# A change to a kernel

A Trainium2 kernel in raw Bass. Each change is traced through the code before it is run; then its result is given, and at the end why.

## The inputs

From the reference program:

~~~python
D_MODEL = 1024
BATCH = 1
SEQ = 512
DEPTH = 1
CHUNK = 64
N_HEADS = 8
HEAD_DIM = 64
D_ATTN = N_HEADS * HEAD_DIM
LEFT_CHUNKS = 8
BAND = (LEFT_CHUNKS + 1) * CHUNK
REL_CLIP = 128
N_REL = 2 * REL_CLIP + 1
D_CONV = D_MODEL // 2
CONV_W = 31
N_BRANCH = 2
D_IN = 2 * D_CONV + 3 * D_ATTN + N_BRANCH * D_MODEL
PEER_HEADS = 8
PEER_NKEYS = 128
PEER_N = PEER_NKEYS * PEER_NKEYS
PEER_DQ = 256
PEER_DH = PEER_DQ // 2
PEER_TOPK = 16
PEER_BLOCK = 128
EPS = 1e-6
NEG_INF = -1e30
kernel_name = 'hybrid_conv_chunkattn_peer_adaln'
_drawn_inputs = setup_inputs
def setup_inputs(seed: int = 0) -> dict:
    key = jax.random.key(seed)
    ks = jax.random.split(key, 24)
    f32 = jnp.float32
    def nrm(k, shape, scale):
        return jax.random.normal(k, shape, f32) * scale
    L, D = DEPTH, D_MODEL
    return {
        'x': nrm(ks[0], (BATCH, SEQ, D), 1.0),
        'c': nrm(ks[1], (BATCH, D), 1.0),
        'w_ada': nrm(ks[2], (L, D, 6 * D), 0.5 * D ** -0.5),
        'b_ada': nrm(ks[3], (L, 6 * D), 0.02),
        'norm1_g': 1.0 + nrm(ks[4], (L, D), 0.1),
        'norm2_g': 1.0 + nrm(ks[5], (L, D), 0.1),
        'w_in': nrm(ks[6], (L, D, D_IN), D ** -0.5),
        'conv_dw': nrm(ks[7], (L, CONV_W, D_CONV), CONV_W ** -0.5),
        'conv_b': nrm(ks[8], (L, D_CONV), 0.02),
        'conv_ln_g': 1.0 + nrm(ks[9], (L, D_CONV), 0.1),
        'conv_ln_b': nrm(ks[10], (L, D_CONV), 0.02),
        'w_conv_out': nrm(ks[11], (L, D_CONV, D), D_CONV ** -0.5),
        'q_norm_g': 1.0 + nrm(ks[12], (L, HEAD_DIM), 0.1),
        'k_norm_g': 1.0 + nrm(ks[13], (L, HEAD_DIM), 0.1),
        'rel_bias': nrm(ks[14], (L, N_HEADS, N_REL), 0.5),
        'w_attn_out': nrm(ks[15], (L, D_ATTN, D), D_ATTN ** -0.5),
        'w_out': nrm(ks[16], (L, D, D), D ** -0.5),
        'peer_wq': nrm(ks[17], (L, D, PEER_HEADS * PEER_DQ), D ** -0.5),
        'peer_keys': nrm(ks[18], (L, PEER_HEADS, 2, PEER_NKEYS, PEER_DH), PEER_DH ** -0.5),
        'peer_u': nrm(ks[19], (L, PEER_N, D), D ** -0.5),
        'peer_v': nrm(ks[20], (L, PEER_N, D), PEER_HEADS ** -0.5),
    }
def setup_inputs(seed=0):
    import zlib
    import numpy as np
    out = dict(_drawn_inputs(seed))
    spreads = {}
    factors = {'b_ada': 4.096,
     'norm1_g': 4.14,
     'norm2_g': 2.697,
     'conv_b': 8.0,
     'conv_ln_g': 4.216,
     'conv_ln_b': 23.077,
     'q_norm_g': 8.0,
     'k_norm_g': 8.0,
     'rel_bias': 4.995}
    for name, (base, spread) in spreads.items():
        noise = np.random.default_rng([zlib.crc32(name.encode()), seed]).standard_normal(out[name].shape)
        drawn = base * np.exp(spread * noise) if base else spread * noise
        out[name] = __import__('jax').numpy.asarray(drawn.astype(out[name].dtype))
    for name, factor in factors.items():
        out[name] = (out[name] * factor).astype(out[name].dtype)
    return out
~~~

## The kernel

This version passes the check below. Parts that the changes do not touch are left out, as marked.

~~~python
from contextlib import ExitStack
import numpy as np
import concourse.bass as bass
from concourse import mybir
ACT = mybir.ActivationFunctionType
ALU = mybir.AluOpType
AX = mybir.AxisListType
F32 = mybir.dt.float32
F32R = mybir.dt.float32r
U32 = mybir.dt.uint32
BF16 = mybir.dt.bfloat16
F16 = mybir.dt.float16
P = 128
T = 512
D = 1024
DC = D // P
TT = T // P
# ... lines 18 to 22 left out
CC = 4
# ... lines 24 to 35 left out
PAR_COLS = _at
GLU0, QK0, V0, MIX0 = 0, 8, 16, 20
# ... lines 38 to 93 left out
assert DOT_LAPS % 2 == 1
C_RING = 8
ADA = 6 * DC
# ... lines 97 to 103 stand in the diff
    return 2 * pair + r % 2, r // 2
def block_program(nc, w_front, w_sh, w_ada, c_d, par_d, const_d, selt_d, x_d, toep_d, keys_d, u_d, v_d, u_rows_d, g_d, a_d, x2_d, cond_d, out_d):
    ctx = ExitStack()
    with ctx:
        def sb(name, shape, dt=F32):
            return ctx.enter_context(nc.sbuf_tensor("sb_" + name, shape, dt))
        def sem(name):
            return ctx.enter_context(nc.semaphore(name))
        w_hi = sb("w_hi", [P, RING, 1024], F32R)
# ... lines 113 to 120 stand in the diff
        par = sb("par", [P, PAR_COLS])
        const = sb("const", [P, 5 * P])
        ones = sb("ones", [P, P])[:, :]
        htok = sb("htok", [P, D])
        selt = htok[0:16, :]
        mod = sb("mod", [P, ADA])
        small = sb("small", [P, 160])
        scr = sb("scr", [P, 13952])
# ... lines 129 to 135 left out
        def at(off, shape):
            n = int(np.prod(shape))
            v = scr[:, off:off + n]
            if len(shape) == 2:
                return v.rearrange("p (a b) -> p a b", b=shape[1])
            if len(shape) == 3:
                return v.rearrange("p (a b c) -> p a b c", b=shape[1], c=shape[2])
            return v
# ... lines 144 to 147 left out
        toep = at(6272, [2, T])
        toeps = [toep[:, 0, :], toep[:, 1, :], htok[:, 0:T], htok[:, T:2 * T]]
        r1 = 7296
        ada = at(r1, [4, 1024])
        ada2 = at(0, [2, 1024])
        cond2 = at(6272, [1024])
        pt = at(r1, [2, TT, T])
        gate = at(r1, [DC, T])
# ... lines 156 to 166 stand in the diff
        tmp = at(12928, [2, T])
        y_add, y_sq = tmp[:, 0, :], tmp[:, 1, :]
        scores = at(0, [TT, 2 * PH, NKEY])
        keys = at(8192, [2 * PH, NKEY])
        qf = at(10240, [2, T])
        wf = wide[:, :, :].rearrange("p a b -> p (a b)")
# ... lines 173 to 226 left out
        def lap_used(lap):
            if isinstance(lap, int) and lap >= DOT_LAPS:
                return EARLY_DOTS + DOT_LAPS * (2 * PICKS_LAP) + (lap - DOT_LAPS) * PICKS_LAP
# ... lines 230 to 236 stand in the diff
        par_in = sem("par_in")
        ones_ok = sem("ones_ok")
        x_in = [sem(f"x_in{i}") for i in range(2)]
        selt_in = sem("selt_in")
        sh_in = [sem(f"sh_in{i}") for i in range(DC)]
        condc_in = sem("condc_in")
# ... lines 243 to 255 stand in the diff
        keys_in = sem("keys_in")
        old_in = [sem(f"old_in{i}") for i in range(2)]
        new_in = [sem(f"new_in{i}") for i in range(2)]
# ... lines 259 to 262 left out
        w_round = sem("w_round")
        w_split = sem("w_split")
        w_used = sem("w_used")
        cond_ok = sem("cond_ok")
        cond_out = sem("cond_out")
        cond2_in = sem("cond2_in")
# ... lines 269 to 274 stand in the diff
        ms_ok = sem("ms_ok")
        rt_early = sem("rt_early")
        rt_ok = sem("rt_ok")
        a_pre = sem("a_pre")
        a_hi = sem("a_hi")
        a_lo = sem("a_lo")
# ... lines 281 to 335 left out
        t3_ok = sem("t3_ok")
        fin_ok = sem("fin_ok")
        def sums_read(n):
# ... lines 339 to 345 stand in the diff
                kind = MIX[n - MIX0]
                return (m_ok, kind[1] + 1) if kind[0] == "out" else (sig_ok, CC + 2 * kind[1] + kind[2] + 1)
# ... lines 348 to 350 left out
        def _(sp):
            for i in range(2):
                half = slice(i * DC // 2, (i + 1) * DC // 2)
                sp.dma_start(x[:, half, :], x_d[half].rearrange("c p t -> p c t")).then_inc(x_in[i], 16)
            def load(n, slot, src):
                if not isinstance(n, int) or n >= RING:
                    sp.wait_ge(w_split, n - RING + 1)
                return sp.dma_start(stage[:, slot, :], src.rearrange("a p n -> p (a n)"))
# ... lines 359 to 385 stand in the diff
                    load(turn * RING + slot, slot, w_front[bass.ds(turn * RING + slot, 1)]).then_inc(w_in[slot], 16)
            with sp.Fori(0, G_FIRST // RING) as turn:
                for slot in range(RING):
                    load(turn * RING + (FRONT + slot), slot, u_d[bass.ds(turn * RING + slot, 1)]).then_inc(w_in[slot], 16)
            def gate_write(part):
                sp.wait_ge(g_cp, (part + 1) * (TB // 4))
                sp.dma_start(g_d[:, :, part:part + 1, :].rearrange("a p n m -> p a (n m)"),
# ... lines 393 to 399 left out
            def tile_free(lap, first):
                if not first:
                    sp.wait_ge(c_mul, lap * (2 * LAP) - 2 * LAP)
            def old_g(lap, s, first=False):
                tile_free(lap, first)
                sp.dma_start(tiles[s][0], g_d[bass.ds(lap, 1)].rearrange("a p n m -> p (a n m)")).then_inc(old_in[s], 16)
# ... lines 406 to 409 left out
            def old_a(lap, s, first=False):
                tile_free(lap, first)
                for i in range(2):
                    sp.wait_ge(a_out[i], lap * (16 * LAP // 2) + 16 * LAP // 2)
                sp.dma_start(a_old[s], a_d[bass.ds(lap * LAP, LAP)].rearrange("a p t -> p a t")).then_inc(at_in[s], 16)
            def lap_loads(lap, s, first=False, last=False):
# ... lines 416 to 418 left out
                for k in range(LAP):
# ... lines 420 to 425 left out
                    if first and k == 0:
                        for i in range(2):
                            sp.wait_ge(gw_out[i], 16 * ND // TB // 2)
# ... lines 429 to 433 left out
                    if k == 1 and last:
                        sp.wait_ge(c_mul, 2 * LAP * (LAPS - 1))
                        sp.wait_ge(x2_out, 16)
                        sp.dma_start(xend, x2_d.rearrange("c p t -> p c t")).then_inc(x2_in, 16)
# ... lines 438 to 443 left out
            for m in range(DC):
                sp.wait_ge(fin_ok, m + 1)
                sp.dma_start(out_d[m], xend[:, m, :]).then_inc(out_in[m % 2], 16)
            for i in range(2):
                sp.wait_ge(out_in[i], 16 * DC // 2)
        @block.gpsimd
# ... lines 450 to 456 stand in the diff
                    pool.wait_ge(qkn_ok, DC)
                elif h >= 4:
                    pool.wait_ge(sb_ok, PAIR * (h // 2 - 1))
                pool.dma_start(toeps[h % 4], toep_d[:, h, :]).then_inc(toep_in[h % 2], 16)
                pool.wait_ge(toep_in[h % 2], 16 * (h // 2 + 1))
                nc.gpsimd.memset(toeps[h % 4][0:CHUNK, T - CHUNK:T], MASKED).then_inc(msk_ok, 1)
            pool.wait_ge(o_ok, HEADS * TT)
            pool.wait_ge(cond_out, 16)
            pool.dma_start(cond2, cond_d.to_broadcast([P, D])).then_inc(cond2_in, 16)
            for n in range(ADA_FIRST, ADA):
                if n >= ADA_FIRST + 2:
                    pool.wait_ge(ada_used, n - 1 - SH_ROW)
                pool.dma_start(ada2[:, n % 2, :], w_ada[n - SH_ROW]).then_inc(ada2_in[n % 2], 16)
            pool.wait_ge(m_ok, DC)
            pool.dma_start(keys[:, :, :], keys_d).then_inc(keys_in, 16)
            def split_unit(n, slot):
                pool.wait_ge(w_round, n + 1)
                if isinstance(n, int):
                    pool.wait_ge(w_split, n)
                else:
                    pool.nop(nofuse=True)
                nc.gpsimd.tensor_tensor(w_lo[:, slot, :], stage[:, slot, :], w_hi[:, slot, :].bitcast(F32),
                                        ALU.subtract).then_inc(w_split, 1)
# ... lines 480 to 511 left out
        def round_unit(act, n, slot):
            act.wait_ge(w_in[slot], 16 * (n // RING + 1) if isinstance(n, int) else n[1])
            nn = n if isinstance(n, int) else n[0]
            if not isinstance(n, int) or n >= RING:
                act.wait_ge(w_used, nn - RING + 1)
            nc.scalar.activation(w_hi[:, slot, :], stage[:, slot, :], ACT.Copy).then_inc(w_round, 1)
        @block.scalar
        def _(act):
            act.dma_start(cond_row, c_d).then_inc(condr_in, 16)
            act.dma_start(cond_col, c_d.rearrange("o (p k) -> (o p) k", k=DC)).then_inc(condc_in, 16)
            act.wait_ge(condc_in, 16)
            nc.scalar.activation(cond_col, cond_col, ACT.Silu).then_inc(condc_ok, 1)
            act.wait_ge(condb_ok, 2)
            for half in range(2):
                nc.scalar.activation(cond[:, half * 512:half * 512 + 512], UB[half][:, :], ACT.Silu).then_inc(cond_ok, 1)
            squares = 0
            def square(src, used):
                nonlocal squares
                if used > 0:
# ... lines 531 to 560 stand in the diff
                nc.scalar.activation(act_hi[:, m, :], wide[:, m, :], ACT.Copy).then_inc(a_hi, 1)
                hi += 1
            for m in range(DC):
                act.wait_ge(mod_ok, m + 1)
# ... lines 565 to 571 stand in the diff
                act.wait_ge(w_used, n + 1)
                if n < QK0:
# ... lines 574 to 578 left out
                elif n < V0:
                    nc.scalar.activation(wide[:, n - QK0, :], pb, ACT.Copy).then_inc(qk_ok, 1)
# ... lines 581 to 585 left out
            act.wait_ge(ms_ok, 2)
            nc.scalar.activation(rstd[0:16, :], rstd[0:16, :], ACT.Sqrt).then_inc(rt_ok, 1)
            act.wait_ge(cond_out, 16)
            for tt in range(TT):
# ... lines 590 to 593 left out
                nc.scalar.activation(vtok[:, tt, :], UB[tt][:, :], ACT.Copy).then_inc(v_ok, 1)
            for s in range(HEADS * TT + LAG + 1):
                if s < HEADS * TT:
                    act.wait_ge(sb_ok, s + 1)
                    nc.scalar.activation(sc(s), sc(s), ACT.Exp,
                                         bias=small[:, 120 + s % 8:121 + s % 8],
                                         accum_out=small[:, 128 + s % 8:129 + s % 8]).then_inc(e_ok, 1)
# ... lines 601 to 603 left out
                if 0 <= r < HEADS * TT:
# ... lines 605 to 609 left out
                    nc.scalar.activation(pt[:, h % 2, 0:q + 1, q * P:(q + 1) * P],
                                         UB[r % 2][:, 0:n].rearrange("p (b q) -> p b q", q=P),
                                         ACT.Copy).then_inc(pt_ok, 1)
# ... lines 613 to 618 left out
            nc.scalar.activation(mix_hi[:, CC + 3, :], UB[3][:, :], ACT.Copy).then_inc(a_hi, 1)
            hi += 1
            def mix_evac(n):
                kind = MIX[n - MIX0]
                if kind[0] == "gate":
                    _, m, br = kind
                    act.wait_ge(w_used, n + 1)
                    nc.scalar.activation(gate[:, m, :] if br else wide[:, m, :], UB[n % 4][:, :], ACT.Sigmoid).then_inc(sig_ok, 1)
            for n in range(MIX0, WOUT0):
                if n == Y_SQ:
                    act.wait_ge(ms_ok, 4)
                    nc.scalar.activation(rstd, rstd, ACT.Sqrt).then_inc(rt_ok, 1)
# ... lines 631 to 639 left out
                if n == Y_OUT - 2:
                    for i in range(CC):
                        act.wait_ge(y_nrm, i + 1)
                        nc.scalar.activation(y[:, i, :], y[:, i, :], ACT.Silu, scale=col("ln_g", i),
                                             bias=col("ln_b", i)).then_inc(y_act, 1)
                        act.wait_ge(y_act, i + 1)
                        nc.scalar.activation(mix_hi[:, i, :], y[:, i, :], ACT.Copy).then_inc(a_hi, 1)
                        hi += 1
            def merged_round(m):
# ... lines 649 to 652 left out
                nc.scalar.activation(act_hi[:, m, :], wide[:, m, :], ACT.Copy).then_inc(a_hi, 1)
                hi += 1
            for m in range(DC):
                merged_round(m)
            for n in range(WOUT0, WQ0):
# ... lines 658 to 669 stand in the diff
                    half = int(m == DC - 1)
                    act.wait_ge(ht_ok, 4 * half + 4)
                    nc.scalar.activation(htok[:, half * 512:half * 512 + 512], XB[half][:, :], ACT.Copy).then_inc(ht_cp, 1)
            def wq_evac(c):
# ... lines 674 to 677 left out
                nc.scalar.activation(qf[:, c % 2, :], UB[n % 4][:, :], ACT.Copy).then_inc(qf_ok, 1)
            def ks_evac(c):
                act.wait_ge(ks_ok, c + 1)
                nc.scalar.activation(scores[:, :, c, :], XB[c % 2][:, :].rearrange("p (t k) -> p t k", t=TT),
                                     ACT.Copy).then_inc(sc_ok, 1)
# ... lines 683 to 691 left out
            nc.scalar.activation(rank_of.rearrange("p (r c) -> p r c", c=P),
                                 iota16.rearrange("p (r o) -> p r o", o=1).to_broadcast([P, TOPK, P]),
                                 ACT.Copy).then_inc(ro_ok, 1)
# ... lines 695 to 787 left out
            for half in range(2):
                for tt in (0, 2):
                    act.wait_ge(o_sum, half * DT + tt + 1)
                    nc.scalar.activation(oend[:, tt, half * 512:half * 512 + 512], bank[half * DT + tt][:, :],
                                         ACT.Copy).then_inc(o_cp[tt], 1)
        @block.vector
        def _(dve):
# ... lines 795 to 803 left out
            def split_unit(n, slot):
                dve.wait_ge(w_round, n + 1)
                nc.vector.tensor_tensor(w_lo[:, slot, :], stage[:, slot, :], w_hi[:, slot, :].bitcast(F32),
                                        ALU.subtract).then_inc(w_split, 1)
            lo = 0
            def lo_part(dst, src, hi_ap):
                nonlocal lo
                dve.wait_ge(a_hi, lo + 1)
                nc.vector.tensor_tensor(dst, src, hi_ap.bitcast(F32), ALU.subtract).then_inc(a_lo, 1)
                lo += 1
            def ada_unit(n, src, by, arrived, value):
                dve.wait_ge(arrived, value)
                nc.vector.tensor_tensor_reduce(src, src, by, 1.0, 0.0, ALU.mult, ALU.add,
                                               mod[:, n:n + 1]).then_inc(ada_used, 1)
            def ada_rest(n):
                if n == ADA_FIRST:
                    dve.wait_ge(cond2_in, 16)
                ada_unit(n, ada2[:, n % 2, :], cond2, ada2_in[n % 2], 16 * ((n - ADA_FIRST) // 2 + 1))
            nc.vector.memset(ones, 1.0).then_inc(ones_ok, 1)
# ... lines 823 to 838 stand in the diff
            def norm_scale(width):
                count["ms"] = count.get("ms", 0) + 1
# ... lines 841 to 856 stand in the diff
                ada_first(DC + m)
                dve.wait_ge(ada_used, ADA_ORDER.index(DC + m) + 1)
                nc.vector.scalar_tensor_tensor(out=small[:, 8 + m:9 + m], in0=mod[:, DC + m:DC + m + 1],
                                               scalar=small[:, 48 + m:49 + m], in1=col("g1", m),
                                               op0=ALU.add, op1=ALU.mult).then_inc(mod_ok, 1)
            def shift_col(m):
# ... lines 863 to 891 stand in the diff
                    w, i = k2 // 2, 2 * pair + k2 % 2
                    src, wt = u[:, i, w:w + T], col("dw", i * TAPS + w)
                    if w == 0:
                        dve.wait_ge(u_ok, i + 1)
                        dve.wait_ge(msk_ok, 1)
                        ins = nc.vector.tensor_scalar(y[:, i, :], src, wt, col("conv_b", i), ALU.mult, ALU.add)
# ... lines 898 to 903 left out
            done = 0
            for n in range(MIX0):
                if QUAD - 2 <= n <= V0:
                    split_unit(n + 2, (n + 2) % RING)
                if n == V0:
                    done = conv(done, 7)
                    split_unit(n + 3, (n + 3) % RING)
                j = n - 1
                if 0 <= j < QK0 and j % 2 == 1:
                    i = j // 2
                    dve.wait_ge(w_used, j + 1)
                    dve.wait_ge(sig_ok, i + 1)
# ... lines 916 to 922 stand in the diff
                    dve.wait_ge(rt_ok, 2)
                    nc.vector.reciprocal(rstd[0:16, :], rstd[0:16, :]).then_inc(ms_ok, 1)
                if n > V0:
                    for m in range((n - V0 - 1) * 3, min((n - V0) * 3, 8)):
                        dve.wait_ge(rb_ok, m + 1)
                        dve.wait_ge(qk_ok, m + 1)
                        nc.vector.scalar_tensor_tensor(out=wide[:, m, :], in0=wide[:, m, :],
                                                       scalar=small[:, 40:41] if m < 4 else col("kg"),
                                                       in1=XB[m % 2][:, :], op0=ALU.mult, op1=ALU.mult
                                                       ).then_inc(qkn_ok, 1)
                        done = conv(done, (4, 3, 2, 3, 3, 2, 3, 2)[m])
                if 4 <= n <= V0:
                    done = conv(done, 6 if n < V0 else 5)
            def o_lo(pair):
                nonlocal lo
                dve.wait_ge(a_hi, lo + 1)
                nc.vector.tensor_tensor(mix_lo[:, CC + pair, :], UB[2 + pair % 2][:, :],
                                        mix_hi[:, CC + pair, :].bitcast(F32), ALU.subtract).then_inc(a_lo, 1)
                lo += 1
            for s in range(HEADS * TT + 4):
# ... lines 943 to 947 left out
                if s < HEADS * TT:
# ... lines 949 to 957 left out
                    nc.vector.tensor_scalar(small[:, 120 + s % 8:121 + s % 8], small[:, 112 + s % 8:113 + s % 8], -1.0,
                                            None, ALU.mult).then_inc(sb_ok, 1)
                if 0 <= r < HEADS * TT:
                    dve.wait_ge(ri_ok, r + 1)
                    nc.vector.tensor_scalar(sc(r), sc(r), small[:, 136 + r % 8:137 + r % 8],
                                            None, ALU.mult).then_inc(p_ok, 1)
                if s >= PAIR + 11 and (s - 11) % PAIR == 0:
                    o_lo((s - 11) // PAIR - 1)
            def merge(m):
                n = MIX0 + MIX.index(("out", m))
                dve.wait_ge(w_used, n + 1)
                dve.wait_ge(sig_ok, CC + 2 * m + 2)
# ... lines 970 to 972 left out
                nc.vector.tensor_tensor(wide[:, m, :], wide[:, m, :], gate[:, m, :], ALU.add).then_inc(m_ok, 1)
            split_unit(MIX0, MIX0 % RING)
            done = conv(done, 4)
# ... lines 976 to 979 left out
            for n in range(MIX0, Y_SUM):
                split_unit(n + 3, (n + 3) % RING)
                done = conv(done, 6)
# ... lines 983 to 985 left out
            dve.wait_ge(tap_ok, CC * TAPS)
            for i in range(1, CC):
                if i > 1:
                    dve.wait_ge(ys_ok, i - 1)
                nc.vector.tensor_tensor(y_add, y[:, 0, :] if i == 1 else y_add, y[:, i, :], ALU.add).then_inc(ys_ok, 1)
            dve.wait_ge(y_sum, 1)
            link(nc.vector.tensor_scalar(rstd, XB[0][:, :], 1.0 / 512, None, ALU.mult))
# ... lines 993 to 1004 stand in the diff
            for n in range(Y_SQ + 3, Y_OUT + 1):
                split_unit(n, n % RING)
# ... lines 1007 to 1009 left out
            for i in range(CC):
                lo_part(mix_lo[:, i, :], y[:, i, :], mix_hi[:, i, :])
            split_unit(Y_OUT + 1, (Y_OUT + 1) % RING)
# ... lines 1013 to 1027 left out
            dve.wait_ge(ada_used, n1 - SH_ROW)
# ... lines 1029 to 1032 left out
            for n in range(WOUT0, WQ0 + 1):
                if n < WQ0:
                    split_unit(n + 2, (n + 2) % RING)
                    ada_rest(ADA_FIRST + n - MIX0)
                m = n - 1 - WOUT0
                if m >= 0:
                    dve.wait_ge(w_used, n)
                    nc.vector.scalar_tensor_tensor(out=x[:, m, :], in0=UB[(n - 1) % 4][:, :],
# ... lines 1041 to 1051 stand in the diff
                    normal(m)
                if m >= 2:
                    lo_part(act_lo[:, m - 2, :], wide[:, m - 2, :], act_hi[:, m - 2, :])
            def first_level(tt, h):
                if h == 0 and tt == 0:
                    dve.wait_ge(a_lo, lo)
# ... lines 1058 to 1109 left out
            def indices(tt, piece):
# ... lines 1111 to 1140 left out
                if part < 2 and rest == 3:
                    if tt >= 1 and part == 0:
                        dve.wait_ge(ijt_ok, tt)
                    sums = eights[:, part, :, :].rearrange("p r k -> p (r k)")
# ... lines 1145 to 1191 left out
            def hot_batch(it, n, first):
# ... lines 1193 to 1196 left out
                parts = bw[:, it % 2, n, :, :].rearrange("p m (a o b) -> p (m a) o b", o=1, b=2)
# ... lines 1198 to 1256 left out
            def lap_ops(j, off, dots=True, last=False):
# ... lines 1258 to 1262 left out
                def add(k):
                    n = 4 * (k // 2) + 2 + k % 2 if dots else k
                    before = n - 1 if k % 2 or not dots else n - 3
                    if isinstance(lap, int) and lap == 0 and k == 0:
                        seen = None
                    elif isinstance(lap, int) and lap == DOT_LAPS and k == 0:
                        seen = lap_used(lap)
                    else:
                        seen = lap_used(lap) + (before + 1)
# ... lines 1272 to 1307 left out
            for half in range(2):
                dve.wait_ge(o_sum, half * DT + 2)
                nc.vector.tensor_copy(oend[:, 1, half * 512:half * 512 + 512], bank[half * DT + 1][:, :]).then_inc(o_cp[1], 1)
                if half == 0:
                    dve.wait_ge(x2_in, 16)
                for m in range(half * DC // 2, (half + 1) * DC // 2):
                    dve.wait_ge(t3_ok, m + 1)
                    nc.vector.scalar_tensor_tensor(out=xend[:, m, :], in0=bank[(m + 6) % 8][:, :],
                                                   scalar=mod[:, 5 * DC + m:5 * DC + m + 1], in1=xend[:, m, :],
                                                   op0=ALU.mult, op1=ALU.add).then_inc(fin_ok, 1)
        @block.tensor
        def _(pe):
            sums = 0
            def sum_squares(m, n, lhs=None, out=None):
                nonlocal sums
                pe.wait_ge(sq_ok, sums + 1)
                nc.tensor.matmul(STAT[:, :] if out is None else out, ones if lhs is None else lhs,
                                 sq[:, sums % 2, :], start=(m == 0), stop=(m == n - 1)).then_inc(sq_used, 1)
                sums += 1
            def product(out, slot, dcs, rhs_hi, rhs_lo, col0=0, inside=None):
                for i, dc in enumerate(dcs):
# ... lines 1329 to 1331 left out
                    nc.tensor.matmul(out, w_hi[:, slot, w], rhs_hi[:, dc, :], start=(i == 0), stop=False)
                    nc.tensor.matmul(out, w_hi[:, slot, w], rhs_lo[:, dc, :], start=False, stop=False)
                    last = nc.tensor.matmul(out, w_lo[:, slot, w], rhs_hi[:, dc, :], start=False,
                                            stop=(i == len(dcs) - 1))
                return last
            def unit(n, inside=None):
                pe.wait_ge(w_split, n + 1)
                if n >= 4:
# ... lines 1340 to 1348 stand in the diff
                            pe.wait_ge(*sums_read(j - 4))
                    out = UB[j % 4][:, :]
                    nc.tensor.matmul(out, w_hi[:, j % RING, w], act_hi[:, dc, :], start=(dc == 0), stop=False)
                    nc.tensor.matmul(out, w_hi[:, j % RING, w], act_lo[:, dc, :], start=False, stop=False)
# ... lines 1353 to 1369 stand in the diff
                last.then_inc(sq_used, DC)
            def norm_spread(k):
                for tt in range(TT):
                    pe.wait_ge(dg_ok, k * TT + tt + 1)
# ... lines 1374 to 1385 stand in the diff
                    nc.tensor.matmul(IDLE[k][:, :], lhs, rhs, start=True, stop=True)
            pe.wait_ge(ones_ok, 1)
            pe.wait_ge(condr_in, 16)
            for half in range(2):
                nc.tensor.matmul(UB[half][:, :], ones[0:1, :], cond_row[:, half * 512:half * 512 + 512], start=True, stop=True
# ... lines 1391 to 1412 stand in the diff
                    sum_squares(n - 1 - QK0, DC, sel[:, n - 1 - QK0, :], STAT[0:16, :])
            sum_squares(DC - 1, DC, sel[:, DC - 1, :], STAT[0:16, :])
            pe.wait_ge(selt_in, 16)
            pe.wait_ge(par_in, 32)
            pe.wait_ge(w_split, MIX0 - 1)
            def spread(m):
                if m == 0:
                    pe.wait_ge(ms_ok, 3)
# ... lines 1421 to 1433 left out
            for tt in range(TT):
                pe.wait_ge(*sums_read(V0 - 4 + tt))
                t = slice(tt * P, (tt + 1) * P)
                if tt == 0:
                    v_part(tt, slice(0, RING - 1))
                    pe.wait_ge(w_split, MIX0)
                    v_part(tt, slice(RING - 1, RING)).then_inc(v_sum, 1)
# ... lines 1441 to 1499 left out
            def mix_unit(n):
                kind = MIX[n - MIX0]
                if kind[0] == "gate":
                    if n - MIX0 < 4 and n % 4 >= 2:
                        pe.wait_ge(a_lo, DC + CC)
# ... lines 1505 to 1507 left out
                pe.wait_ge(w_split, n + 1)
# ... lines 1509 to 1511 left out
                if m == 0:
                    pe.wait_ge(a_lo, DC + 2 * CC)
                product(UB[n % 4][:, :], n % RING, range(CC), mix_hi, mix_lo)
                product(XB[m % 2][:, :], n % RING, range(CC, 2 * CC), mix_hi, mix_lo).then_inc(w_used, 1)
            for n in range(MIX0, Y_SUM):
                mix_unit(n)
            pe.wait_ge(ys_ok, CC - 1)
            nc.tensor.matmul(XB[0][:, :], ones, y_add, start=True, stop=True).then_inc(y_sum, 1)
            unit(Y_SUM)
            def y_squares():
                pe.wait_ge(yq_ok, CC - 1)
                nc.tensor.matmul(STAT[:, :], ones, y_sq, start=True, stop=True).then_inc(sq_used, CC)
            unit(Y_SQ, inside=y_squares)
            sums += CC
            for n in range(Y_SQ + 1, WOUT0):
                mix_unit(n)
            merged_lo = DC + 2 * CC
            for dc in range(DC):
                chunk(WOUT0, 2, dc, merged_lo)
# ... lines 1531 to 1537 stand in the diff
            h2_lo = merged_lo + DC
            def key_scores(c):
# ... lines 1540 to 1562 left out
            def slab(t, per, b):
                q = t * per + b
                pe.wait_ge(w_split, q + (FRONT + 1))
# ... lines 1566 to 1684 left out
def layouts(i):
# ... lines 1686 to 1701 left out
    w_ada = w["w_ada"][0].T.reshape(ADA, P, D)
    dw = w["conv_dw"][0].reshape(TAPS, CC, P).transpose(2, 1, 0).reshape(P, CC * TAPS)
    par = np.concatenate([cols(w["b_ada"][0]), cols(w["norm1_g"][0]), cols(w["norm2_g"][0]), dw,
                          cols(w["conv_b"][0]), cols(w["conv_ln_g"][0]), cols(w["conv_ln_b"][0]),
                          np.tile(w["q_norm_g"][0], 2)[:, None], np.tile(w["k_norm_g"][0], 2)[:, None]], axis=1)
    const = np.zeros((P, 5 * P), np.float32)
# ... lines 1708 to 1743 left out
~~~

## The check

Each version is built for the chip and then run in the instruction-level simulator with its race detector on. The run must end, and the outputs must be finite and agree with the reference within bounds. A version can fail by a data race, a semaphore race, a deadlock, NaN or inf, wrong values, a read of memory that it has not written, or a refusal by the build. The simulator fills memory that was never written with NaN and refuses most reads of bytes that still belong to an earlier tile. The race detector takes semaphore waits and drains, with what follows from them, as order. Queue order serves between TensorE's matmuls and transposes, except in the row-tile case below; on another engine it does not order a compute instruction's write after an earlier compute instruction's read, whatever the distance. It also counts as data races, when nothing orders them, two engines on one PSUM bank and 32-partition quadrant, reads included; two matmuls from different row tiles of one tiling mode into one bank and quadrant; and two Pool instructions in which different Q7 cores both read or both write the same 16 partitions, the cores being counted from each operand's start partition. A wait on an engine's compute instruction covers its earlier compute instructions. Most reads of SBUF or PSUM bytes last written under another tensor's name are refused, padding included.

## Change 1, to the kernel above

~~~diff
--- before.py
+++ after.py
@@ -97,7 +97,11 @@
 ADA_FIRST = 2 * DC
 SH_ROW = 4
 QUAD = 4
-ADA_ORDER = (8, 4, 9, 10, 5, 11, 6, 12, 7, 13, 14, 15)
+POOL_FIRST_UNITS = (2, 3)
+CHUNKS = ([(0, 0), (1, 0)], [(0, 1), (1, 1), (2, 0)],
+          [(0, 2), (1, 2), (2, 1), (2, 2), (3, 0), (3, 1), (3, 2)]) + tuple([(n, dc) for n in range(QUAD)] for dc in range(3, DC))
+VECTOR_SQUARES = (1, 2, 3, 5, 7)
+ADA_ORDER = (8, 9, 10, 11, 4, 12, 5, 13, 6, 14, 7, 15)
 assert sorted(ADA_ORDER) == list(range(SH_ROW, ADA_FIRST))
 def att(s):
     pair, r = divmod(s, PAIR)
@@ -113,8 +117,10 @@
         w_lo = sb("w_lo", [P, RING, 1024], F32R)
         act_hi = sb("act_hi", [P, DC, T], F32R)
         act_lo = sb("act_lo", [P, DC, T], F32R)
+        mix_at = nc.sbuf_base
         mix_hi = sb("mix_hi", [P, DC, T], F32R)
         mix_lo = sb("mix_lo", [P, DC, T], F32R)
+        spare = nc.alloc_sbuf_tensor_at("sb_spare", [P, 2 * DC * T], F32, offset=mix_at)
         stage = sb("stage", [P, RING, 1024])
         x = sb("x", [P, DC, T])
         wide = sb("wide", [P, DC, T])
@@ -156,11 +162,15 @@
         sq = at(11392, [2, T])
         rstd = at(12416, [T])
         cond = at(0, [1024])
-        sqsum = (at(1024, [T]), at(10240, [T]))
+        sqsum = at(10240, [T])
+        factors = at(1024, [T])
         sh_w = at(2176, [DC, SH_ROW * P])
-        sh_row = scr[0:1, 1536:1536 + SH_ROW * P]
         cond_row = scr[0:1, 12928:12928 + D]
         cond_col = small[:, 24:24 + DC]
+        def ada_col(n):
+            if n < 4:
+                return ada[:, n, :]
+            return spare[:, (n - 4) * D:(n - 3) * D]
         def sc(s):
             h, q = att(s)
             return at(11392 + h % 2 * (TT * (TT + 1) // 2 * P) + q * (q + 1) // 2 * P, [(q + 1) * P])
@@ -230,7 +240,7 @@
             return lap * (2 * PICKS_LAP) + EARLY_DOTS
         bank = [ctx.enter_context(nc.psum_tensor(f"bank{b}", [P, 512], F32)) for b in range(8)]
         SB = bank[0:4]
-        SHR, SHC = bank[0], bank[2]
+        SHC = bank[2]
         IDLE = bank[3], bank[0], bank[7]
         STAT, XB = bank[1], (bank[2], bank[3])
         UB = bank[4:8]
@@ -243,13 +253,14 @@
         condc_ok = sem("condc_ok")
         condr_in = sem("condr_in")
         condb_ok = sem("condb_ok")
-        sh_sum = sem("sh_sum")
-        sh_cp = sem("sh_cp")
         shm_ok = sem("shm_ok")
         dg_ok = sem("dg_ok")
         nb_ok = sem("nb_ok")
         shc_ok = sem("shc_ok")
-        ada_in = [sem(f"ada_in{i}") for i in range(4)]
+        ada_in = [sem(f"ada_in{i}") for i in range(ADA_FIRST - SH_ROW)]
+        sx_act = sem("sx_act")
+        sx_dve = sem("sx_dve")
+        nf_ok = sem("nf_ok")
         ada2_in = [sem(f"ada2_in{i}") for i in range(2)]
         w_in = [sem(f"w_in{i}") for i in range(RING)]
         toep_in = [sem(f"toep_in{i}") for i in range(2)]
@@ -269,6 +280,7 @@
         ada_used = sem("ada_used")
         mod_ok = sem("mod_ok")
         n_pre = sem("n_pre")
+        np_ok = sem("np_ok")
         sq_ok = sem("sq_ok")
         sa_ok = sem("sa_ok")
         sq_used = sem("sq_used")
@@ -339,7 +351,7 @@
             if n < QK0:
                 return (sig_ok if n % 2 == 0 else u_ok), n // 2 + 1
             if n < V0:
-                return sq_ok, DC + n - QK0 + 1
+                return sq_ok, n - QK0 + 1
             if n < MIX0:
                 return v_ok, n - V0 + 1
             if n < WOUT0:
@@ -359,27 +371,20 @@
             def sh_load(k):
                 sp.dma_start(sh_w[:, k, :], w_sh[k]).then_inc(sh_in[k], 16)
             def ada_load(n):
-                if n >= 4:
-                    sp.wait_ge(ada_used, n - 3)
-                sp.dma_start(ada[:, n % 4, :], w_ada[n]).then_inc(ada_in[n % 4], 16)
+                sp.dma_start(ada_col(n), w_ada[n]).then_inc(ada_in[n], 16)
             def front_load(n):
                 load(n, n, w_front[n:n + 1]).then_inc(w_in[n], 16)
+            sp.dma_start(par[:, :], par_d).then_inc(par_in, 16)
+            sp.dma_start(const[:, :], const_d).then_inc(par_in, 16)
             ada_load(0)
-            sh_load(0)
-            sh_load(1)
-            sp.dma_start(const[:, :], const_d).then_inc(par_in, 16)
-            sp.dma_start(par[:, :], par_d).then_inc(par_in, 16)
-            sh_load(2)
-            sh_load(3)
-            ada_load(1)
-            ada_load(2)
-            for k in range(4, DC):
+            for k in range(DC):
                 sh_load(k)
             front_load(0)
             front_load(1)
+            ada_load(1)
             front_load(2)
             front_load(3)
-            for n in range(3, ADA_FIRST - SH_ROW):
+            for n in range(2, ADA_FIRST - SH_ROW):
                 ada_load(n)
             with sp.Fori(1, FRONT // RING) as turn:
                 for slot in range(RING):
@@ -450,7 +455,16 @@
         def _(pool):
             pool.wait_ge(cond_ok, 2)
             pool.dma_start(cond_d, cond[0:1, :]).then_inc(cond_out, 16)
-            pool.wait_ge(sh_cp, 1)
+            pool.wait_ge(nf_ok, 1)
+            for m in range(2, DC):
+                if m == DC - 1:
+                    for n in POOL_FIRST_UNITS:
+                        pool.wait_ge(w_round, n + 1)
+                        pool.wait_ge(w_split, n)
+                        nc.gpsimd.tensor_tensor(w_lo[:, n, :], stage[:, n, :], w_hi[:, n, :].bitcast(F32),
+                                                ALU.subtract).then_inc(w_split, 1)
+                nc.gpsimd.tensor_tensor(wide[:, m, :], x[:, m, :], factors, ALU.mult).then_inc(np_ok, 1)
+            pool.wait_ge(shm_ok, 1)
             nc.gpsimd.memset(u[:, :, 0:TAPS - 1], 0.0).then_inc(msk_ok, 1)
             for h in range(HEADS):
                 if h in (2, 3):
@@ -531,30 +545,31 @@
                     act.wait_ge(sq_used, used)
                 nc.scalar.activation(sq[:, squares % 2, :], src, ACT.Square).then_inc(sq_ok, 1)
                 squares += 1
-            def norm_square(m, k):
+            def norm_square(m):
                 if m >= 2:
-                    act.wait_ge(sa_ok, k * (DC - 2) + max(m - 2, 1))
+                    act.wait_ge(sa_ok, max(m - 2, 1))
                 square(x[:, m, :], squares - 1 if m < 2 else 0)
             for m in range(DC):
                 if m % (DC // 2) == 0:
                     act.wait_ge(x_in[m // (DC // 2)], 16)
-                norm_square(m, 0)
+                if m not in VECTOR_SQUARES:
+                    nc.scalar.activation(wide[:, m, :], x[:, m, :], ACT.Square).then_inc(sx_act, 1)
             act.wait_ge(ones_ok, 2)
             nc.scalar.activation(small[:, 42:43], ones[:, 0:1], ACT.Sqrt).then_inc(rt_early, 1)
-            def token_roots(n):
+            def token_roots(n, sums):
                 act.wait_ge(ms_ok, n)
-                nc.scalar.activation(small[:, 32:32 + TT], small[:, 32:32 + TT], ACT.Sqrt, scale=1.0 / D, bias=small[:, 41:42]
+                nc.scalar.activation(small[:, 32:32 + TT], sums, ACT.Sqrt, scale=1.0 / D, bias=small[:, 41:42]
                                      ).then_inc(rt_ok, 1)
-            token_roots(1)
-            for n in range(2):
-                round_unit(act, n, n)
-            act.wait_ge(sh_sum, 1)
-            nc.scalar.activation(sh_row, SHR[0:1, 0:SH_ROW * P], ACT.Copy).then_inc(sh_cp, 1)
-            round_unit(act, 2, 2)
+            token_roots(1, STAT[:, 0:TT])
+            act.wait_ge(n_pre, 2)
+            nc.scalar.activation(factors, STAT[:, :], ACT.Copy).then_inc(nf_ok, 1)
             hi = 0
             def norm_chunk(m, done, scale, shift):
                 nonlocal hi
-                act.wait_ge(n_pre, done + m + 1)
+                if done or m < 2:
+                    act.wait_ge(n_pre, (2 if done else 0) + m + 1)
+                else:
+                    act.wait_ge(np_ok, m - 1)
                 nc.scalar.activation(wide[:, m, :], wide[:, m, :], ACT.Identity, scale=scale, bias=shift
                                      ).then_inc(a_pre, 1)
                 act.wait_ge(a_pre, done + m + 1)
@@ -565,7 +580,11 @@
                 act.wait_ge(shc_ok, max(m, SH_ROW) + 1)
                 norm_chunk(m, 0, small[:, 8 + m:9 + m], mod[:, m:m + 1])
                 if m == 0:
-                    round_unit(act, QUAD - 1, QUAD - 1)
+                    round_unit(act, 0, 0)
+                    round_unit(act, 1, 1)
+                if m == 1:
+                    round_unit(act, 2, 2)
+                    round_unit(act, 3, 3)
                     act.dma_start(selt, selt_d).then_inc(selt_in, 16)
             def evac(n):
                 pb = UB[n % 4][:, :]
@@ -658,12 +677,12 @@
                 m = n - WOUT0 - 1
                 if m >= 0:
                     act.wait_ge(x2_ok, m + 1)
-                    norm_square(m, 1)
+                    norm_square(m)
                 round_unit(act, n + 3, (n + 3) % RING)
             nc.scalar.activation(small[:, 43:44], ones[:, 0:1], ACT.Sqrt).then_inc(rt_early, 1)
             act.wait_ge(x2_ok, DC)
-            norm_square(DC - 1, 1)
-            token_roots(5)
+            norm_square(DC - 1)
+            token_roots(5, small[:, 32:32 + TT])
             for m in range(DC):
                 norm_chunk(m, DC, small[:, 16 + m:17 + m], mod[:, 3 * DC + m:3 * DC + m + 1])
                 if m in (5, DC - 1):
@@ -823,16 +842,16 @@
             nc.vector.memset(small[:, 41:42], EPS).then_inc(ones_ok, 1)
             def ada_first(c):
                 n = ADA_ORDER.index(c)
-                ada_unit(c, ada[:, n % 4, :], cond, ada_in[n % 4], 16 * (n // 4 + 1))
-            def add_squares(m, k):
-                seen = k * (DC - 2) + m - 1
-                dve.wait_ge(sq_ok, k * (2 * DC + CC) + m + 1)
+                ada_unit(c, ada_col(n), cond, ada_in[n], 16)
+            def add_squares(m):
+                dve.wait_ge(sq_ok, DC + CC + m + 1)
                 if m >= 2:
-                    dve.wait_ge(sa_ok, seen)
-                nc.vector.tensor_tensor(sqsum[k], sq[:, 0, :] if m == 1 else sqsum[k], sq[:, m % 2, :], ALU.add
+                    dve.wait_ge(sa_ok, m - 1)
+                nc.vector.tensor_tensor(sqsum, sq[:, 0, :] if m == 1 else sqsum, sq[:, m % 2, :], ALU.add
                                         ).then_inc(sa_ok, 1)
-            for m in range(1, DC - 1):
-                add_squares(m, 0)
+            for m in VECTOR_SQUARES:
+                dve.wait_ge(x_in[m // (DC // 2)], 16)
+                nc.vector.tensor_tensor(wide[:, m, :], x[:, m, :], x[:, m, :], ALU.mult).then_inc(sx_dve, 1)
             dve.wait_ge(par_in, 32)
             link(nc.vector.tensor_scalar(small[:, 40:41], col("qg"), HD ** -0.5, None, ALU.mult))
             link(nc.vector.tensor_scalar(small[:, 48:48 + DC], col("b_ada", DC, DC), 1.0, None, ALU.add))
@@ -841,16 +860,18 @@
                 nc.vector.tensor_scalar(rstd, STAT[:, :], 1.0 / width, EPS, ALU.mult, ALU.add).then_inc(ms_ok, 1)
                 dve.wait_ge(rt_ok, count["ms"])
                 link(nc.vector.reciprocal(rstd, rstd))
-            def token_scale(k):
+            def token_diagonals():
                 count["ms"] = count.get("ms", 0) + 1
-                dve.wait_ge(sq_used, DC + k * (2 * DC + CC))
-                nc.vector.tensor_reduce(small[:, 32:32 + TT], STAT[:, 0:2 * TT].rearrange("p (a t) -> p t a", a=2), AX.X, ALU.add
-                                        ).then_inc(ms_ok, 1)
                 dve.wait_ge(rt_ok, count["ms"])
                 link(nc.vector.reciprocal(small[:, 36:36 + TT], small[:, 32:32 + TT]))
                 for tt in range(TT):
                     nc.vector.tensor_scalar(rstd[:, tt * P:(tt + 1) * P], ident, small[:, 36 + tt:37 + tt], None, ALU.mult
                                             ).then_inc(dg_ok, 1)
+            def token_scale():
+                dve.wait_ge(sq_used, 2 * DC + CC)
+                nc.vector.tensor_reduce(small[:, 32:32 + TT], STAT[:, 0:2 * TT].rearrange("p (a t) -> p t a", a=2), AX.X, ALU.add
+                                        ).then_inc(ms_ok, 1)
+                token_diagonals()
             def normal(m):
                 nc.vector.tensor_tensor(wide[:, m, :], x[:, m, :], STAT[:, :], ALU.mult).then_inc(n_pre, 1)
             def scale_col(m):
@@ -863,29 +884,24 @@
                 ada_first(m)
                 dve.wait_ge(ada_used, ADA_ORDER.index(m) + 1)
                 nc.vector.tensor_tensor(mod[:, m:m + 1], mod[:, m:m + 1], col("b_ada", m), ALU.add).then_inc(shc_ok, 1)
+            token_diagonals()
             dve.wait_ge(cond_ok, 2)
             scale_col(0)
-            token_scale(0)
-            shift_col(SH_ROW)
             dve.wait_ge(nb_ok, 1)
             normal(0)
             normal(1)
-            scale_col(1)
-            split_unit(0, 0)
-            split_unit(1, 1)
             dve.wait_ge(shm_ok, 1)
             nc.vector.tensor_tensor(mod[:, 0:SH_ROW], SHC[:, 0:SH_ROW], col("b_ada", 0, SH_ROW), ALU.add).then_inc(shc_ok, SH_ROW)
-            for m in range(DC):
-                if 0 < m < DC - 1:
-                    normal(m + 1)
-                if 0 < m < DC - 1:
-                    scale_col(m + 1)
+            lo_part(act_lo[:, 0, :], wide[:, 0, :], act_hi[:, 0, :])
+            for n in range(QUAD):
+                if n not in POOL_FIRST_UNITS:
+                    split_unit(n, n)
+            for m in range(1, DC):
+                scale_col(m)
+                if SH_ROW <= m + 1 < DC:
+                    shift_col(m + 1)
                 lo_part(act_lo[:, m, :], wide[:, m, :], act_hi[:, m, :])
-                if m == 0:
-                    for n in range(2, QUAD):
-                        split_unit(n, n)
-                elif SH_ROW + m < DC:
-                    shift_col(SH_ROW + m)
+            dve.wait_ge(w_split, QUAD)
             def conv(first, n):
                 for k in range(first, min(first + n, CC * TAPS)):
                     pair, k2 = divmod(k, 2 * TAPS)
@@ -916,7 +932,7 @@
                     nc.vector.tensor_tensor(u[:, i, TAPS - 1:], tmp[:, i % 2, :], UB[j % 4][:, :],
                                             ALU.mult).then_inc(u_ok, 1)
                 if n == V0:
-                    dve.wait_ge(sq_used, 2 * DC)
+                    dve.wait_ge(sq_used, DC)
                     count["ms"] += 1
                     nc.vector.tensor_scalar(rstd[0:16, :], STAT[0:16, :], 1.0 / HD, EPS, ALU.mult, ALU.add
                                             ).then_inc(ms_ok, 1)
@@ -993,12 +1009,12 @@
             for i in range(CC):
                 nc.vector.tensor_tensor(y[:, i, :], y[:, i, :], rstd, ALU.subtract).then_inc(y_ok, 1)
             for i in range(1, CC):
-                dve.wait_ge(sq_ok, 2 * DC + i + 1)
+                dve.wait_ge(sq_ok, DC + i + 1)
                 if i > 1:
                     dve.wait_ge(yq_ok, i - 1)
                 nc.vector.tensor_tensor(y_sq, sq[:, 0, :] if i == 1 else y_sq, sq[:, i % 2, :], ALU.add).then_inc(yq_ok, 1)
             split_unit(Y_SUM + 3, (Y_SUM + 3) % RING)
-            dve.wait_ge(sq_used, 2 * DC + CC)
+            dve.wait_ge(sq_used, DC + CC)
             norm_scale(512)
             for i in range(CC):
                 nc.vector.tensor_tensor(y[:, i, :], y[:, i, :], rstd, ALU.mult).then_inc(y_nrm, 1)
@@ -1041,11 +1057,11 @@
                                                    scalar=mod[:, 2 * DC + m:2 * DC + m + 1], in1=x[:, m, :],
                                                    op0=ALU.mult, op1=ALU.add).then_inc(x2_ok, 1)
                 if m >= 2:
-                    add_squares(m - 1, 1)
+                    add_squares(m - 1)
             dve.wait_ge(ada_used, ADA - SH_ROW)
             link(nc.vector.tensor_tensor(mod[:, n1:ADA], mod[:, n1:ADA], col("b_ada", n1, ADA - n1), ALU.add))
             dve.wait_ge(step, count["step"])
-            token_scale(1)
+            token_scale()
             dve.wait_ge(nb_ok, 2)
             for m in range(DC + 2):
                 if m < DC:
@@ -1340,9 +1356,11 @@
                     pe.wait_ge(*sums_read(n - 4))
                 product(UB[n % 4][:, :], n % RING, range(DC), act_hi, act_lo, inside=inside).then_inc(w_used, 1)
             def chunk(n, width, dc, first_lo):
-                pe.wait_ge(a_lo, first_lo + dc + 1)
-                w = slice(dc * P, (dc + 1) * P)
-                for j in range(n, n + width):
+                parts([(j, dc) for j in range(n, n + width)], first_lo + dc + 1)
+            def parts(which, lows):
+                pe.wait_ge(a_lo, lows)
+                for j, dc in which:
+                    w = slice(dc * P, (dc + 1) * P)
                     if dc == 0:
                         pe.wait_ge(w_split, j + 1)
                         if j >= 4:
@@ -1353,17 +1371,23 @@
                     last = nc.tensor.matmul(out, w_lo[:, j % RING, w], act_hi[:, dc, :], start=False, stop=(dc == DC - 1))
                     if dc == DC - 1:
                         last.then_inc(w_used, 1)
-            def norm_sums(k):
+            def token_sums(m):
+                for tt in range(TT):
+                    last = nc.tensor.matmul(STAT[:, tt:tt + 1], wide[:, m, tt * P:(tt + 1) * P], ones[:, 0:1],
+                                            start=(m == 0 and tt == 0), stop=(m == DC - 1 and tt == TT - 1))
+                if m == DC - 1:
+                    last.then_inc(ms_ok, 1)
+            def norm_sums():
                 nonlocal sums
-                pe.wait_ge(sa_ok, (k + 1) * (DC - 2))
+                pe.wait_ge(sa_ok, DC - 2)
                 for tt in range(TT):
-                    nc.tensor.matmul(STAT[:, tt:tt + 1], sqsum[k][:, tt * P:(tt + 1) * P], ones[:, 0:1], start=True, stop=True)
-                    if k and tt % 2:
+                    nc.tensor.matmul(STAT[:, tt:tt + 1], sqsum[:, tt * P:(tt + 1) * P], ones[:, 0:1], start=True, stop=True)
+                    if tt % 2:
                         keep_warm(1, 1)
                 sums += DC
                 pe.wait_ge(sq_ok, sums)
                 for tt in range(TT):
-                    if k and tt == 2:
+                    if tt == 2:
                         keep_warm(1, 1)
                     last = nc.tensor.matmul(STAT[:, TT + tt:TT + tt + 1], sq[:, 1, tt * P:(tt + 1) * P], ones[:, 0:1],
                                             start=True, stop=True)
@@ -1374,12 +1398,13 @@
                     last = nc.tensor.matmul(STAT[:, tt * P:(tt + 1) * P], ones, rstd[:, tt * P:(tt + 1) * P],
                                             start=True, stop=True)
                 last.then_inc(nb_ok, 1)
-            def shift_rows(k):
+            def shift_columns(k):
                 pe.wait_ge(sh_in[k], 16)
-                last = nc.tensor.matmul(SHR[0:1, 0:SH_ROW * P], cond_col[:, k:k + 1], sh_w[:, k, :],
-                                        start=(k == 0), stop=(k == DC - 1))
+                for m in range(SH_ROW):
+                    last = nc.tensor.matmul(SHC[:, m:m + 1], sh_w[:, k, m * P:(m + 1) * P], cond_col[:, k:k + 1],
+                                            start=(k == 0 and m == 0), stop=(k == DC - 1 and m == SH_ROW - 1))
                 if k == DC - 1:
-                    last.then_inc(sh_sum, 1)
+                    last.then_inc(shm_ok, 1)
             def keep_warm(n, k):
                 lhs, rhs = ((ones, x[:, 0, :]), (mix_hi[:, 0, 0:P], mix_hi[:, 0, :]), (act_hi[:, 0, 0:P], act_hi[:, 0, :]))[k]
                 for _ in range(n):
@@ -1391,22 +1416,20 @@
                                  ).then_inc(condb_ok, 1)
             for _ in range(14):
                 nc.tensor.matmul(IDLE[0][:, 0:P], ones, ones, start=True, stop=True)
+            for m in range(DC):
+                if m in VECTOR_SQUARES:
+                    pe.wait_ge(sx_dve, VECTOR_SQUARES.index(m) + 1)
+                else:
+                    pe.wait_ge(sx_act, m + 1 - sum(v < m for v in VECTOR_SQUARES))
+                token_sums(m)
             pe.wait_ge(condc_ok, 1)
-            pe.wait_ge(x_in[0], 16)
             for k in range(DC):
-                shift_rows(k)
-                if k == 1:
-                    norm_sums(0)
                 if k == 3:
                     norm_spread(0)
-            keep_warm(1, 0)
-            pe.wait_ge(sh_cp, 1)
-            for m in range(SH_ROW):
-                last = nc.tensor.matmul(SHC[:, m:m + 1], sh_row[:, m * P:(m + 1) * P], ones[0:1, 0:1], start=True, stop=True)
-            last.then_inc(shm_ok, 1)
+                shift_columns(k)
             keep_warm(3, 0)
             for dc in range(DC):
-                chunk(0, QUAD, dc, 0)
+                parts(CHUNKS[dc], dc + 1)
             for n in range(QUAD, V0):
                 unit(n)
                 if n > QK0:
@@ -1531,7 +1554,7 @@
             for n in range(WOUT0 + 2, WQ0):
                 unit(n)
             keep_warm(6, 1)
-            norm_sums(1)
+            norm_sums()
             keep_warm(4, 1)
             norm_spread(1)
             keep_warm(6, 1)
~~~

### Trace

1. The diff, hunk by hunk.
- Constants: `POOL_FIRST_UNITS`, `CHUNKS`, `VECTOR_SQUARES`, and a new `ADA_ORDER` (8, 9, 10, 11, 4, 12, 5, 13, 6, 14, 7, 15).
- SBUF: `spare` is laid over `mix_hi`/`mix_lo`; `factors` is at scr 1024..1536; `sqsum` is a single tile at 10240; `sh_row` is gone; `ada_col` is new.
- PSUM: `SHR` (bank 0) is gone, `SHC` stays in bank 2.
- Semaphores: 12 `ada_in`, plus `sx_act`, `sx_dve`, `nf_ok`, `np_ok`; `sh_sum` and `sh_cp` are gone.
- `sums_read`: the `sq_ok` value drops by DC.
- SP: new load order, no `ada_used` wait.
- Pool: splits units 2 and 3, makes `wide[:, 2..7]`, and sets the `u` mask after `shm_ok`.
- ACT: three squares into `wide`, roots read from STAT, a copy to `factors`, rounding moved.
- DVE: five squares, `token_diagonals`, a new front sequence, changed counts.
- PE: `token_sums`, `shift_columns`, `parts(CHUNKS)`.

2. Does `spare` fit? Column 11 ends at (11-3)*1024 = 8192 words, which is 2*DC*T. `mix_hi` and `mix_lo` hold 4096 words each. `spare` is written by DMA and read by `ada_unit` under its own name, and `mix_hi` is first filled by later ACT copies. What `nc.sbuf_base` returns is not printed, so no fault rests on it.

3. Do the first squares reach PE in order? `VECTOR_SQUARES` is (1, 2, 3, 5, 7). ACT makes m = 0, 4, 6. The PE waits on `sx_act` are 1 for m=0, 4+1-3 = 2 for m=4, and 7-4 = 3 for m=6. The `sx_dve` waits are 1..5. Each producer waited for its own half of `x_in`. This closes.

4. Do the STAT columns add up right with one `start`? `start=(m == 0 and tt == 0)` clears the written-bits of the whole bank on the written quadrants. Columns 1..3 then find their bits clear and overwrite at m=0, and later m accumulate; the Trainium skill's PSUM page states this rule. `shift_columns` uses the same form in bank 2. The product `sh_w.T @ cond_col` gives the old row as a column, so the values hold.

5. Is STAT shared safely? PE's last sum raises `ms_ok` to 1, and ACT reads STAT in `token_roots(1, ...)` and raises `rt_ok`. DVE writes the diagonals (`dg_ok` 1..4), and PE overwrites STAT in `norm_spread(0)` and raises `nb_ok`. DVE reads it in `normal(0)` and `normal(1)`, so `n_pre` = 2, and only then does ACT copy it to `factors`. No two engines meet in bank 1.

6. Counts that lost eight, or six for `n_pre`. `sq_used`: 8 after the QK units, 12 after y, 20 at `token_scale`, matching DC, DC + CC and 2*DC + CC. `sq_ok` in `add_squares` is 12 + m + 1. The second norm's `n_pre` wait is 2 + m + 1. `squares` enters the second norm at 12, still even, so slot parity holds. Some `square` callers are left out.

7. Pool's part. `wide[:, m, :]` is written after `nf_ok`, which follows all of PE's reads of the squares through `nb_ok` and `n_pre`. ACT waits `np_ok` m-1: 1 for m=2, 6 for m=7. For the splits, Pool waits `w_split` 2 and then 3, above DVE's two increments for units 0 and 1. These orders close, provided DVE arrives at those splits.

8. Does `ADA_ORDER` match the calls? DVE calls 8 before the loop. In the loop m=1 gives 9, m=2 gives 10, m=3 gives 11 then 4, m=4 gives 12 then 5, m=5 gives 13 then 6, m=6 gives 14 then 7, m=7 gives 15. This agrees with the tuple. The first `shift_col` (column 4) therefore stands at loop trip m=3.

9. Who meets ACT's wait on `shc_ok`? The unchanged context line is `act.wait_ge(shc_ok, max(m, SH_ROW) + 1)`. For m=0 it asks for max(0, 4) + 1 = 5. The printed increments are `.then_inc(shc_ok, SH_ROW)`, worth 4, and one per `shift_col`. Before the change, `shift_col(SH_ROW)` ran right after `token_scale(0)`, giving 1, and the add of the four columns brought it to 5 before any `lo_part`. So the constant 5 was met there.

After the change DVE runs: `token_diagonals()`, `scale_col(0)`, `normal(0)`, `normal(1)`, wait `shm_ok`, the four-column add (`shc_ok` = 4), then `lo_part(act_lo[:, 0, :], ...)`. With `lo` = 0 that last call does `dve.wait_ge(a_hi, 1)`.

10. Can `a_hi` reach 1 with `shc_ok` at 4? In the front part `a_hi` is raised only inside `norm_chunk`, by the `act_hi[:, m, :]` copy. `norm_chunk(0, ...)` comes after ACT's wait for `shc_ok` 5 in program order, and `hi` starts at 0 just before. The fifth `shc_ok` needs `shift_col(4)`, which DVE reaches only at loop trip m=3, behind `lo_part` for chunks 0, 1 and 2. ACT waits for DVE and DVE waits for ACT.

11. Could another engine break the cycle? Pool, after `nf_ok`, makes m = 2..6 and then waits `w_round` 3 for unit 2. ACT's rounds of 0 and 1 follow its `norm_chunk(0)`, and the round of 2 follows chunk 1, so Pool stops as well. PE finishes `shift_columns` and `keep_warm(3, 0)`, then waits for `a_lo` 1 in `parts(CHUNKS[0], 1)`. Neither PE nor Pool raises `shc_ok` or `a_hi` in any printed line. SP's loads do not touch them either.

12. Remaining places, briefly. The move of the `u` mask from `sh_cp` to `shm_ok` still puts it after all reads of `sh_w`. `factors` lies beside `cond` (0..1024) and below `sh_w` (2176 on), so those do not overlap. These points change nothing about the stop.

13. Weighing. Banks, squares, counts and the ada order hold as far as printed. The cycle of steps 9 and 10 occurs on every schedule: ACT needs `shc_ok` 5 while DVE has given 4 and waits for `a_hi` 1. It is met in the first norm, before any race or wrong value found here. The forecast is a deadlock.

Verdict before the run: it deadlocks (chance of passing: 3 in 100).

### Result

The version deadlocked.

~~~text
DeadlockException: Deadlock detected!
simulate(): machine quiescent with 17 timeline(s) still parked — deadlock:
  core 0 I-13192: parked on SemWait { wait: SyncWait { sync_type: semaphore, id: 158, ant_name: Some("w_split"), wait_mode: sem_ge_reg, wait_value: None, wait_reg: Some("SP_tmp_88") }, receive_overhead_ns: 0 }
  core 0 I-1843: parked on SemWait { wait: SyncWait { sync_type: semaphore, id: 120, ant_name: Some("shc_ok"), wait_mode: sem_ge_imm, wait_value: Some(5), wait_reg: None }, receive_overhead_ns: 4 }
  core 0 I-3759: parked on SemWait { wait: SyncWait { sync_type: semaphore, id: 174, ant_name: Some("a_hi"), wait_mode: sem_ge_imm, wait_value: Some(1), wait_reg: None }, receive_overhead_ns: 7 }
[cut]
~~~

## Trying a fix

Steps 9 and 10 found it: the message's `shc_ok` wait for 5 is ACT's at m=0, its `a_hi` wait for 1 is DVE's first `lo_part`. Chunks 0 to 3 need only SH_ROW = 4 columns; chunk m >= 4 needs m + 1.

~~~diff
--- before.py
+++ after.py
@@ -578,5 +578,5 @@
             for m in range(DC):
                 act.wait_ge(mod_ok, m + 1)
-                act.wait_ge(shc_ok, max(m, SH_ROW) + 1)
+                act.wait_ge(shc_ok, max(m + 1, SH_ROW))
                 norm_chunk(m, 0, small[:, 8 + m:9 + m], mod[:, m:m + 1])
                 if m == 0:
~~~

For m = 0 to 3 ACT now waits for 4, which DVE's four-column add supplies before its first `lo_part`. For m = 4 to 7 it waits for 5 to 8, and DVE's trip m - 1 supplies each before its own `lo_part`. Pool's two splits follow the rounds of units 2 and 3, so that order closes too. The remaining risk is a race or a left-out count behind the first stop. Chance of passing: 84 in 100.

The patched version passed the check.

The run confirms that the front part no longer stops and that no race or left-out count behind the first stop fails the check; the patched version was not run on a chip. The patch cures the fault: the wait still covers the column that each chunk reads. It gives up no overlap and no part of the change.

## Why change 1 failed

The rule comes from the code: a wait never ends if the increment it needs lies behind a wait on output that the waiter makes only after its own wait. In the kernel before the change, `shift_col(SH_ROW)` ran before the four-column add and before any `lo_part`, so the count was reached without anything that the scalar engine makes after its wait on `shc_ok`. A chip would hang too, since the engines meet only through semaphores; not run there.

The trace in hindsight. The forecast was right. Steps 9 and 10 decided it, and they hold; step 11 rightly found that Pool and PE add nothing to either count. Step 2 left the value of `nc.sbuf_base` open, and step 6 left some `square` callers unseen; the patched version keeps those parts, and its pass settles both for the simulator. The trace named no second fault, and the run showed none.

To carry over. When a change moves the producers of a counted semaphore later in an engine's program, recompute every wait on that count, and check that the increment it needs does not stand behind a wait on output that the waiter makes only after that wait. Output made earlier is harmless: in the patched version the fifth `shc_ok` stands behind `a_hi` 1 to 3, which ACT raises before it waits for 5.
